# A change to a kernel

A Trainium2 kernel in raw Bass. Each change is traced through the code before it is run; then its result is given, and at the end why.

## The inputs

From the reference program:

~~~python
D_MODEL = 1024
BATCH = 1
SEQ = 512
DEPTH = 1
SSD_EXPAND = 2
SSD_D_INNER = SSD_EXPAND * D_MODEL
SSD_HEAD_DIM = 64
SSD_N_HEADS = SSD_D_INNER // SSD_HEAD_DIM
SSD_N_GROUPS = 4
SSD_HEADS_PER_GROUP = SSD_N_HEADS // SSD_N_GROUPS
SSD_D_STATE = 128
SSD_CONV_WIDTH = 4
SSD_CHUNK = 128
SSD_CONV_DIM = SSD_D_INNER + 2 * SSD_N_GROUPS * SSD_D_STATE
DT_MIN = 1e-3
DT_MAX = 1e-1
SC_WIDTH = D_MODEL
SC_CONV_WIDTH = 3
N_BRANCHES = 2
D_FF = 2816
FFN_CONV_WIDTH = 3
EPS = 1e-6
IN_SPLIT_SIZES = (SSD_D_INNER, SSD_CONV_DIM, SSD_N_HEADS,
                  SC_WIDTH, SC_WIDTH, SC_WIDTH, N_BRANCHES * D_MODEL)
D_IN_PROJ = sum(IN_SPLIT_SIZES)
HEAD_DIM = 64
MIX_WIDTH = D_MODEL
FOURIER_WIDTH = MIX_WIDTH // 2
ATTN_WIDTH = MIX_WIDTH - FOURIER_WIDTH
N_FOURIER_GROUPS = FOURIER_WIDTH // HEAD_DIM
N_SLOTS = ATTN_WIDTH // HEAD_DIM
DILATED_CONFIGS = ((128, 1), (512, 4), (2048, 16))
N_CFG = len(DILATED_CONFIGS)
N_ATTN_HEADS = N_SLOTS * N_CFG
NORM_EPS = 1e-6
def setup_inputs(seed=0):
    out = dict(first_inputs(seed))
    for name, value in second_inputs(seed + 1).items():
        if name != "x":
            out[name + "_2"] = value
    return out
def setup_inputs(seed=0):
    import zlib
    import numpy as np
    out = dict(_drawn_inputs(seed))
    spreads = {}
    factors = {'mix_post_g': 3.247,
     'ssd_conv_b': 8.0,
     'ssd_d': 4.335,
     'ssd_norm_g': 5.893,
     'ffn_pre_g': 2.853,
     'ffn_post_g': 3.795,
     'ffn_conv_b': 6.899,
     'norm_w_2': 6.819,
     'q_norm_w_2': 8.0,
     'k_norm_w_2': 8.0}
    for name, (base, spread) in spreads.items():
        noise = np.random.default_rng([zlib.crc32(name.encode()), seed]).standard_normal(out[name].shape)
        drawn = base * np.exp(spread * noise) if base else spread * noise
        out[name] = __import__('jax').numpy.asarray(drawn.astype(out[name].dtype))
    for name, factor in factors.items():
        out[name] = (out[name] * factor).astype(out[name].dtype)
    return out
~~~

## The kernel

This version passes the check below. Parts that the changes do not touch are left out, as marked.

~~~python
from contextlib import ExitStack
import numpy as np
import concourse.bass as bass
from concourse import mybir
ALU = mybir.AluOpType
ACT = mybir.ActivationFunctionType
AX = mybir.AxisListType
F32 = mybir.dt.float32
F32R = mybir.dt.float32r
P = 128
S = 512
NT = S // P
D = 1024
DB = D // P
KT = 8
UW = KT * P
# ... lines 17 to 47 left out
FIRST_BANKS = (7, 3, 0, 1, 2, 7)
# ... lines 49 to 63 left out
def build(nc, arrays):
    with ExitStack() as ctx:
# ... lines 66 to 145 left out
        ada0 = [at(f"ada0{b}", FREE + o * KB, [P, KT, 2 * P])
# ... lines 147 to 152 left out
        c_rep = g("c_rep", [P, KT, 32])
        dt_raw = g("dt_raw", [P, KT * SSD_HEADS])
# ... lines 155 to 217 left out
        ps = ctx.enter_context(nc.psum_tensor("ps", [P, 8, S], F32))
# ... lines 219 to 246 left out
        mod0_ready = sem("mod0_ready")
        x_turned = sem("x_turned")
        xn_ready = sem("xn_ready")
        hf_ready = sem("hf_ready")
        h_hi_ready = sem("h_hi_ready")
        h_lo_ready = sem("h_lo_ready")
# ... lines 253 to 287 left out
        def norm_sems(k):
            return {n: sem(f"n{k}_{n}") for n in
                    ("product", "squared", "root", "inverse", "scaled", "added", "rows", "turned",
                     "full_act", "full_dve", "hi", "lo")}
# ... lines 292 to 377 left out
        def home_of(u):
            return home.get(u, (pair_slots[u % 2], u - 1))
# ... lines 380 to 387 left out
        def _(sp):
# ... lines 389 to 394 left out
            def first_raw(u, hv):
                w, landed = slice(hv * S, (hv + 1) * S), (first_raw_in[u - 1], raw_landed[u % 4])[hv]
# ... lines 397 to 413 left out
            sp.dma_start(dt_raw[:], arrays["stream"][0, :, 0:KT * SSD_HEADS]).then_inc(dt_raw_in, 16)
# ... lines 415 to 451 left out
        def _(pool):
            def split(u, raw_slot, slot, landed):
                pool.wait_ge(raw_landed[raw_slot], landed)
                hi, lo = slot
                for hv in range(2):
                    w = slice(hv * S, (hv + 1) * S)
                    nc.gpsimd.tensor_scalar(hi[:, w], raw[:, raw_slot, w], 1.0, 1.0, ALU.mult,
                                            ALU.mult).then_inc(split_hi, 1)
                for hv in range(2):
                    w = slice(hv * S, (hv + 1) * S)
                    pool.wait_ge(split_hi, 2 * (u - 5) + hv + 1)
                    ins = nc.gpsimd.tensor_tensor(lo[:, w], raw[:, raw_slot, w], hi[:, w].bitcast(F32),
                                                  ALU.subtract)
                ins.then_inc(split_done, 1)
            def split_first(u, hv):
                (hi, lo), w = home_of(u)[0], slice(hv * S, (hv + 1) * S)
                pool.wait_ge((first_raw_in[u - 1], raw_landed[u % 4])[hv], 16)
                nc.gpsimd.tensor_scalar(hi[:, w], raw[:, u % 4, w], 1.0, 1.0, ALU.mult, ALU.mult).then_inc(first_hi, 1)
                pool.wait_ge(first_hi, 4 * hv + u)
                nc.gpsimd.tensor_tensor(lo[:, w], raw[:, u % 4, w], hi[:, w].bitcast(F32),
                                        ALU.subtract).then_inc((first_half, split_done)[hv], 1)
            nc.gpsimd.memset(ssd_acc[:], 0.0).then_inc(acc_cleared, 1)
            pool.wait_ge(setup, 1)
            for hv in range(2):
                for u in range(1, 5):
                    if u == 4 and hv == 0:
                        pool.wait_ge(mod0_formed, 1)
                        pool.wait_ge(h_lo_ready, 1)
                    if u == 1 and hv == 1:
                        pool.wait_ge(h_lo_ready, 2)
                    split_first(u, hv)
            for u in range(5, UNITS):
                slot, dead = home_of(u)
                pool.wait_ge(units_done, 1 + dead)
                if u == U_UP + 3:
                    pool.wait_ge(mix_steps, 1 + 4 * DB)
                split(u, u % 4, slot, 16 * ((u - 1) // 4 + 1))
        @block.tensor
        def _(pe):
            def unit(u, slot, bank, free=None, x_hi=h_hi, x_lo=h_lo, k0=0, tiles=KT, at_k=0, start=True,
                     stop=True, last=True, signal=None, each=None):
                if at_k == 0:
                    pe.wait_ge(split_done, u + 1)
                if free is not None:
                    pe.wait_ge(*free)
                hi, lo = pair_slots[slot] if isinstance(slot, int) else slot
                for k in range(tiles):
                    if each is not None:
                        pe.wait_ge(each[0], each[1] + each[2] * k)
                    w = slice((at_k + k) * P, (at_k + k + 1) * P)
                    nc.tensor.matmul(ps[:, bank], hi[:, w], x_hi[:, k0 + k],
                                     start=start and k == 0, stop=False)
                    nc.tensor.matmul(ps[:, bank], hi[:, w], x_lo[:, k0 + k], start=False, stop=False)
                    mm = nc.tensor.matmul(ps[:, bank], lo[:, w], x_hi[:, k0 + k],
                                          start=False, stop=stop and k == tiles - 1)
                if signal is not None:
                    mm.then_inc(signal, 1)
                elif last:
                    mm.then_inc(units_done, 1)
            def tiles(u, slot, bank, x_hi, x_lo, at_, of, ready=False, free=None, start=False, signal=None):
                if ready:
                    pe.wait_ge(split_done, u + 1)
                    pe.wait_ge(*free)
                for m, (t, k) in enumerate(zip(at_, of)):
                    w = slice(t * P, (t + 1) * P)
                    nc.tensor.matmul(ps[:, bank], w_hi[:, slot, w], x_hi[:, k], start=start and m == 0, stop=False)
                    nc.tensor.matmul(ps[:, bank], w_hi[:, slot, w], x_lo[:, k], start=False, stop=False)
                    mm = nc.tensor.matmul(ps[:, bank], w_lo[:, slot, w], x_hi[:, k], start=False,
                                          stop=signal is not None and m == len(of) - 1)
                if signal is not None:
                    mm.then_inc(signal, 1)
            def turn_x(b, t):
                return nc.tensor.transpose(ps[:, X_BANKS[b], t * P:(t + 1) * P], x_tok[:, t, b * P:(b + 1) * P], ident)
            def form_mod(b):
                pe.wait_ge(ada0_in[b], 16)
                if b == 0:
                    pe.wait_ge(c_spread, 1)
                else:
                    pe.wait_ge(mod0_copied, b)
                for k in range(KT):
                    strip = slice(32 * (k % 4), 32 * (k % 4) + 32)
                    mm = nc.tensor.matmul(ps[strip, 2, 0:2 * P], c_rep[:, k], ada0[b][:, k], start=(k < 4),
                                          stop=(k >= 4), skip_group_check=True)
                mm.then_inc(mod0_formed, 1)
            def turn_mod(b):
                pe.wait_ge(mod0_copied, b + 1)
                if b:
                    pe.wait_ge(mod0_ready, 2 * b - 1)
                for m in range(2):
# ... lines 541 to 547 stand in the diff
                        pe.wait_ge(first_half, u)
                        pe.wait_ge(*((root_copied, 1), (xn_ready, 2), (xn_ready, 3), (xn_ready, 4))[u - 1])
                    if k == 4:
                        pe.wait_ge(split_done, u + 1)
# ... lines 552 to 563 stand in the diff
                pe.wait_ge(xn_ready, DB)
                for k in range(KT):
                    strip = slice(32 * (k % 4), 32 * (k % 4) + 32)
                    mm = nc.tensor.matmul(ps[strip, DT_BANK], dt_raw[:, k * SSD_HEADS:(k + 1) * SSD_HEADS], hf[k][:],
                                          start=(k < 4), stop=(k >= 4), skip_group_check=True)
                mm.then_inc(units_done, 1)
            def keep_busy(n, bank=2):
                for _ in range(n):
                    nc.tensor.matmul(ps[:, bank, 2 * P:3 * P], ones[:], ones[:], start=True, stop=True)
            pe.wait_ge(setup, 1)
            keep_busy(9)
            pe.wait_ge(ident_in, 16)
            for t in range(NT):
                pe.wait_ge(x_in[t], 16)
                for b in range(5):
                    mm = turn_x(b, t)
                    if t == NT - 1:
                        mm.then_inc(x_turned, 1)
                if t < NT - 1:
                    keep_busy(2)
            def turn_late(b):
                pe.wait_ge(xn_ready, {5: 1, 6: 5, 7: 6}[b])
                for t in range(NT):
                    mm = turn_x(b, t)
                mm.then_inc(x_turned, 1)
            for t in range(NT):
                pe.wait_ge(root_formed, t + 1)
# ... lines 591 to 602 stand in the diff
            first_tiles(0, (4,))
            form_mod(2)
            first_tiles(1, (1,))
            turn_late(7)
            first_tiles(1, (2,))
            turn_mod(2)
            first_tiles(1, (3, 4))
            for k in range(2, KT - 1):
                form_mod(k + 1)
# ... lines 612 to 619 stand in the diff
                pe.wait_ge(xn_ready, DB)
                for c in range(NT):
                    mm = nc.tensor.matmul(ps[:, 5, c * SSD_HEADS:(c + 1) * SSD_HEADS], dtr[:, 0, c * P:(c + 1) * P],
                                          head_sum, start=True, stop=True)
                mm.then_inc(dt_turned, 1)
            def sum_dt():
                pe.wait_ge(dt_steps, 15)
                nc.tensor.matmul(ps[:, 5, P:2 * P], causal, dtw[:, 0], start=True, stop=True)
                for c in range(NT):
                    mm = nc.tensor.matmul(ps[0:SSD_HEADS, 4, c * P:(c + 1) * P],
                                          dtw[:, 0, c * SSD_HEADS:(c + 1) * SSD_HEADS], causal, start=True,
                                          stop=True)
                mm.then_inc(dt_turned, 1)
            def group_sums(g):
                pe.wait_ge(gate_steps, 1 + 16 * g + 7)
                pe.wait_ge(y_squared, 1 + 2 * g + 2)
                pe.wait_ge(setup, 7)
                nc.tensor.matmul(ps[:, 4], ones_r[:], xst_hi[:], start=True, stop=False)
                nc.tensor.matmul(ps[:, 4], ones_r[:], xst_lo[:], start=False, stop=True).then_inc(group_sum, 1)
            def y_half(u, slot, n, g, bank, free):
                if n == 0:
                    pe.wait_ge(gate_steps, 1 + 16 * g + 16)
                unit(u, slot, bank, free, y_hi, y_lo, tiles=4, at_k=4 * (n % 2),
                     signal=half_done if n % 2 == 0 else units_done)
            def group(g, first):
                def u_(s):
                    return U_GRP + s if first else U_NEXT + N_GRP * (g - 1) + s
                def conv(j):
                    bank = FIRST_BANKS[j] if first else UNIT_BANKS[j % 3]
                    if first:
                        free = {4: (mod0_copied, KT), 5: (conv_taps, 3)}[j]
                    elif j >= 3:
                        free = (conv_taps, 18 * g + 3 * (j - 3) + 3)
                    else:
                        free = ((evacuated, E_GRP + 6 * g), (sc_steps, 1 + 10 * g - 4), (sc_steps, 1 + 10 * g))[j]
                    unit(u_(j), home_of(u_(j))[0] if first else (1 + j) % 2, bank, free)
                def y(m):
                    for n in (2 * m, 2 * m + 1):
                        free = (conv_taps, 18 * g + 3 * (n + 3) + 3) if n < 3 else (acc_steps, 8 * (g - 1) + n - 2)
                        y_half(u_(6 + m), (1 + m) % 2, n, g - 1, UNIT_BANKS[n % 3], free)
                def z(b):
                    if b == 3:
                        free = (evacuated, E_GRP + 6 * g + 1)
                    elif first:
                        free = (conv_taps, 3 * (b + 1) + 3)
                    else:
                        free = (acc_steps, 8 * (g - 1) + b + 6)
                    unit(u_((6 if first else 10) + b), (1 + b) % 2, UNIT_BANKS[(b + 2) % 3], free)
                def sc(e):
                    free = ((evacuated, E_GRP + 6 * g + 2), (evacuated, E_GRP + 6 * g + 3),
                            (evacuated, E_GRP + 6 * g + 4), (evacuated, E_GRP + 6 * g + 5),
                            (sc_steps, 1 + 10 * g + 1), (sc_steps, 1 + 10 * g + 5))[e]
                    unit(u_((10 if first else 14) + e), (1 + e) % 2, UNIT_BANKS[e % 3], free)
                def turn(c):
                    pe.wait_ge(chunk_steps, 1 + CHUNKS * g + (CHUNK * (c - 1) + 4 if c else 0))
                    if c == 0:
                        pe.wait_ge(dt_tokens, 1)
                        pe.wait_ge(gate_steps, 1 + 16 * g)
                    cols = slice(c * P, (c + 1) * P)
                    pe.wait_ge(conv_out, 6 * g + 6)
                    nc.tensor.matmul(ps[:, 5, 0:P], BT[:, cols], CT[:, cols], start=True, stop=True)
                    if c < NT - 1:
                        nc.tensor.transpose(ps[:, 5, P:2 * P], BT[:, cols], ident)
                    for b in range(4):
                        mm = nc.tensor.transpose(ps[:, 4, b * P:(b + 1) * P], xcT[:, b, cols], ident)
                    mm.then_inc(chunk_inputs, 1)
                def state(c):
                    pe.wait_ge(chunk_steps, 1 + CHUNKS * g + CHUNK * c + 10)
                    pe.wait_ge(state_steps, 1 + 5 * g + (0, 1, 3)[c])
                    nc.tensor.matmul(ps[:, 7], bn_hi[:, c % 2], xst_hi[:], start=True, stop=False)
                    nc.tensor.matmul(ps[:, 7], bn_hi[:, c % 2], xst_lo[:], start=False, stop=False)
                    nc.tensor.matmul(ps[:, 7], bn_lo[:, c % 2], xst_hi[:], start=False, stop=True).then_inc(s_done, 1)
                def outputs(c):
                    pe.wait_ge(chunk_steps, 1 + CHUNKS * g + CHUNK * c + (7 if c < NT - 1 else 4))
                    pe.wait_ge(gate_steps, 1 + 16 * g + max(c - 1, 0))
                    if c:
                        pe.wait_ge(state_steps, 1 + 5 * g + (1, 3, 5)[c - 1])
                    for h in range(HEADS_G):
                        rows, hc = slice(64 * (h % 2), 64 * (h % 2) + 64), slice(h * HP, (h + 1) * HP)
                        out = ps[rows, 6 - 4 * (c % 2), (h // 2) * P:(h // 2 + 1) * P]
# ... lines 700 to 747 left out
            for i, part in enumerate(MIX_PARTS):
                u = U_MIX + i
                if part == LAST_Y:
                    for n in (n_y, n_y + 1):
                        y_half(u, home_of(u)[0], n, GROUPS - 1, UNIT_BANKS[len(frees) % 3], frees[-3])
# ... lines 753 to 758 left out
                unit(u, home_of(u)[0], UNIT_BANKS[len(frees) % 3], frees[-3], sc_hi if sc else h_hi, sc_lo if sc else h_lo)
# ... lines 760 to 768 left out
            def one_class(r, u, x_hi, x_lo, first, last):
                q = slice(r * P, (r + 1) * P)
                hi, lo = home_of(u)[0]
                for hv in range(2):
                    out, w = ps[:, 2 * r + hv], slice(hv * S, (hv + 1) * S)
                    nc.tensor.matmul(out, x_hi[:, q], hi[:, w], start=first, stop=False)
                    nc.tensor.matmul(out, x_hi[:, q], lo[:, w], start=False, stop=False)
                    mm = nc.tensor.matmul(out, x_lo[:, q], hi[:, w], start=False, stop=last)
# ... lines 777 to 783 left out
            def two_classes(u, bank, pair, n, ks=range(KT)):
                if pair == 0 and ks[0] == 0:
                    pe.wait_ge(split_done, u + 1)
                cols = slice(2 * pair * P, 2 * (pair + 1) * P)
                hi, lo = home_of(u)[0]
                for k in ks:
                    if k % 4 == 0:
                        pe.wait_ge(n["lo"], ((3, 4), (6, 8))[pair][k // 4])
                    w = slice(k * P, (k + 1) * P)
                    nc.tensor.matmul(ps[:, bank, cols], hi[:, w], h_hi[:, k, cols],
                                     start=(pair == 0 and k == 0), stop=False, skip_group_check=True)
                    nc.tensor.matmul(ps[:, bank, cols], hi[:, w], h_lo[:, k, cols], start=False, stop=False,
                                     skip_group_check=True)
                    mm = nc.tensor.matmul(ps[:, bank, cols], lo[:, w], h_hi[:, k, cols], start=False,
                                          stop=(k == KT - 1), skip_group_check=True)
                if pair and ks[-1] == KT - 1:
                    mm.then_inc(units_done, 1)
            def across_norm(n, u, operands, units, banks, then):
# ... lines 802 to 824 left out
                two_classes(units + 2, banks[2], 0, n, range(4, KT))
                two_classes(units + 3, banks[3], 0, n)
                for m in range(AHEAD):
                    two_classes(units + m, banks[m], 1, n, range(4))
                    then(m)
                    two_classes(units + m, banks[m], 1, n, range(4, KT))
# ... lines 831 to 901 left out
            def token_transform(a):
                pe.wait_ge(fv_ready, 2 * a + 2)
                odd = ps[:, 7, 2 * P:S]
                for t in (1, 3):
                    cols = slice((t - 1) * P, (t + 1) * P)
                    nc.tensor.matmul(odd, fv[:, t, 0:P], dft[:, 0, cols], start=(t == 1), stop=False)
                    nc.tensor.matmul(odd, fv[:, t, P:2 * P], dft[:, 1, cols], start=False, stop=(t == 3))
                for n, t in enumerate((0, 2)):
                    out, cols = ps[:, 7, n * P:(n + 1) * P], slice((4 + n) * P, (5 + n) * P)
# ... lines 911 to 913 left out
            def scores(a, r):
                q = slice(r * P, (r + 1) * P)
                if r == 0:
                    pe.wait_ge(qk_moved, 5 * (a + 1))
                    pe.wait_ge(biased, 1 + 8 * a)
                    for cfg in range(1, CFG):
                        for h in range(2):
                            rows = slice(64 * h, 64 * h + 64)
                            nc.tensor.matmul(ps[:, 2 + h, (cfg + 1) * P:(cfg + 2) * P], qk[rows, cfg, q],
                                             qk[rows, 2 + cfg, q], start=True, stop=True, skip_group_check=True)
                else:
                    for cfg in range(1, CFG):
                        for t in range(NT):
                            strip = slice(32 * t, 32 * t + 32)
                            for h in range(2):
                                rows = slice(64 * h, 64 * h + 64)
# ... lines 930 to 932 left out
                for t in range(NT):
                    strip = slice(32 * t, 32 * t + 32)
                    for h in range(2):
                        rows = slice(64 * h, 64 * h + 64)
# ... lines 937 to 946 left out
            def attend(a, r):
# ... lines 948 to 953 left out
                for cfg in range(1, CFG):
                    for h in range(2):
                        rows = slice(64 * h, 64 * h + 64)
# ... lines 957 to 962 left out
            def attend_near(a):
                for t in range(NT):
                    for m in range(2):
                        for h in range(2):
                            rows = slice(64 * h, 64 * h + 64)
# ... lines 968 to 995 left out
            def out_tile(n, t):
# ... lines 997 to 1009 left out
                slot, q, w = u % 2, slice(t * P, (t + 1) * P), slice(at_, at_ + S)
# ... lines 1011 to 1052 left out
            hi, lo = last_slot
            for hv in range(2):
                w = slice(hv * S, (hv + 1) * S)
                for t in range(NT):
                    out, q = ps[:, LAST_BANKS[hv][t]], slice(t * P, (t + 1) * P)
                    if hv == 0 and t == 0:
                        pe.wait_ge(out_added, NT)
                    nc.tensor.matmul(out, yo_hi[:, 7, q], hi[:, w], start=(hv == 0), stop=False)
                    nc.tensor.matmul(out, yo_hi[:, 7, q], lo[:, w], start=False, stop=False)
                    nc.tensor.matmul(out, yo_lo[:, 7, q], hi[:, w], start=False,
                                     stop=True).then_inc(out_sums, 1)
        @block.scalar
        def _(act):
# ... lines 1066 to 1080 left out
            for b in range(DB):
# ... lines 1082 to 1092 left out
                act.wait_ge(xn_ready, b + 1)
# ... lines 1094 to 1099 left out
            def group(g, first):
# ... lines 1101 to 1110 left out
                def bias_in(j):
# ... lines 1112 to 1114 left out
                    bank = ps[:, FIRST_BANKS[j] if first else UNIT_BANKS[j % 3]]
# ... lines 1116 to 1268 left out
            def norm(n, unit_no, then, scale, shift):
# ... lines 1270 to 1292 left out
                def hi(r, hv):
                    act.wait_ge(n["full_act" if hv else "full_dve"], r + 1)
                    A(h_hi[:, 4 * hv:4 * hv + 4, r * P:(r + 1) * P],
                      hn[:, r % 2, hv * S:(hv + 1) * S].rearrange("p (b i) -> p b i", b=4),
                      ACT.Copy).then_inc(n["hi"], 1)
# ... lines 1298 to 1302 left out
                hi(0, 0)
                hi(0, 1)
                product(2, 4)
                full(1)
                hi(1, 0)
                hi(1, 1)
# ... lines 1309 to 1313 left out
                hi(2, 0)
                hi(3, 0)
                hi(2, 1)
                hi(3, 1)
# ... lines 1318 to 1320 left out
            def up_round(i):
# ... lines 1322 to 1330 left out
                def hi(p):
# ... lines 1332 to 1337 left out
                hi(0)
                tap_in(3)
                silu(1)
                hi(1)
# ... lines 1342 to 1463 left out
            for hv in range(2):
                cols = slice(hv * S, (hv + 1) * S)
# ... lines 1466 to 1476 left out
            for hv in range(2):
                for t in range(NT):
                    cols = slice(hv * S, (hv + 1) * S)
# ... lines 1480 to 1483 left out
        def _(dve):
# ... lines 1485 to 1491 left out
            V.tensor_copy(c_rep[:], small[:, 0:8].unsqueeze(2).broadcast_to([P, KT, 32])).then_inc(c_spread, 1)
# ... lines 1493 to 1504 left out
            def scale_x(b):
                dve.wait_ge(x_turned, b + 1)
                TT(xn[:, b], ps[:, X_BANKS[b]], roots_by_token[:], ALU.mult).then_inc(xn_ready, 1)
            def first_h(b):
                dve.wait_ge(mod0_ready, 2 * b + 2)
                TS(hf[b][:], xn[:, b], coef[:, 0, b:b + 1], mod[:, b:b + 1], ALU.mult, ALU.add).then_inc(hf_ready, 1)
                dve.wait_ge(hf_ready, b + 1)
                dve.wait_ge(h_hi_ready, b + 1)
                TT(h_lo[:, b], hf[b][:], h_hi[:, b].bitcast(F32), ALU.subtract).then_inc(h_lo_ready, 1)
# ... lines 1514 to 1590 left out
            def group(g, first):
# ... lines 1592 to 1594 left out
                def taps(j):
                    dve.wait_ge(conv_biased, 6 * g + j + 1)
                    bank = FIRST_BANKS[j] if first else UNIT_BANKS[j % 3]
# ... lines 1598 to 1808 left out
            def norm(n, m, scale, shift):
# ... lines 1810 to 1831 left out
                def lo(r, hv, hi_no):
                    dve.wait_ge(n["hi"], hi_no)
                    at_ = (slice(None), slice(4 * hv, 4 * hv + 4), slice(r * P, (r + 1) * P))
# ... lines 1835 to 1860 left out
            def up_round(i):
                for p in range(2):
                    for j in (2 * p, 2 * p + 1):
                        dve.wait_ge(evacuated, E_UP + 4 * i + j + 1)
                        for k, late in ((1, 1), (0, 2)):
# ... lines 1866 to 1868 left out
                            same, before = slice(late * P, S), slice(0, S - late * P)
# ... lines 1870 to 2013 left out
def lay_out(i):
# ... lines 2015 to 2026 left out
    units.append(np.concatenate([dt.reshape(KT, P, SSD_HEADS).transpose(1, 0, 2).reshape(P, KT * SSD_HEADS),
                                 zero((P, UW - KT * SSD_HEADS), np.float32)], 1))
# ... lines 2029 to 2115 left out
    return {
        "stream": stream,
        "ada_first": f["ada_w"][0].reshape(KT, P, 6, DB, P)[:, :, :2].transpose(3, 1, 0, 2, 4).reshape(DB, P, 2 * KT * P),
# ... lines 2119 to 2138 left out
~~~

## The check

Each version is built for the chip and then run in the instruction-level simulator with its race detector on. The run must end, and the outputs must be finite and agree with the reference within bounds. A version can fail by a data race, a semaphore race, a deadlock, NaN or inf, wrong values, a read of memory that it has not written, or a refusal by the build. The simulator fills memory that was never written with NaN and refuses most reads of bytes that still belong to an earlier tile.

## Change 1, to the kernel above

~~~diff
--- before.py
+++ after.py
@@ -541,7 +541,7 @@
                     mm = nc.tensor.matmul(ps[:, 4, 2 * b + m:2 * b + m + 1], mod0_rows[:, b % 2, m * P:(m + 1) * P],
                                           eps[:, 2:3], start=True, stop=True)
                 mm.then_inc(mod0_sums, 1)
-            def first_tiles(k, us):
+            def first_high(k, us):
                 pe.wait_ge(h_hi_ready, k + 1)
                 for u in us:
                     if k == 0:
@@ -552,12 +552,18 @@
                     (hi, lo), out, w = home_of(u)[0], ps[:, FIRST_BANKS[u - 1]], slice(k * P, (k + 1) * P)
                     nc.tensor.matmul(out, hi[:, w], h_hi[:, k], start=(k == 0), stop=False, skip_group_check=True)
                     nc.tensor.matmul(out, lo[:, w], h_hi[:, k], start=False, stop=False, skip_group_check=True)
-                    if u == us[0]:
-                        pe.wait_ge(h_lo_ready, k + 1)
+            def first_low(k, us):
+                pe.wait_ge(h_lo_ready, k + 1)
+                for u in us:
+                    hi, out, w = home_of(u)[0][0], ps[:, FIRST_BANKS[u - 1]], slice(k * P, (k + 1) * P)
                     mm = nc.tensor.matmul(out, hi[:, w], h_lo[:, k], start=False, stop=(k == KT - 1),
                                           skip_group_check=True)
                     if k == KT - 1:
                         mm.then_inc(units_done, 1)
+            def first_tiles(k, us):
+                for u in us:
+                    first_high(k, (u,))
+                    first_low(k, (u,))
             def dt_tiles():
                 pe.wait_ge(h_lo_ready, KT)
                 pe.wait_ge(dt_raw_in, 16)
@@ -591,12 +597,12 @@
                 mm = nc.tensor.matmul(ps[:, 7, t * P:(t + 1) * P], ones[:], root_diag[:, t], start=True, stop=True)
             mm.then_inc(root_spread, 1)
             form_mod(0)
+            turn_mod(0)
             turn_late(5)
-            turn_mod(0)
-            keep_busy(6, 7)
-            first_tiles(0, (1,))
             form_mod(1)
-            first_tiles(0, (2,))
+            keep_busy(2, 7)
+            first_high(0, (1, 2))
+            first_low(0, (1, 2))
             turn_mod(1)
             first_tiles(0, (3,))
             turn_late(6)
@@ -612,8 +618,10 @@
                 first_tiles(k, (1, 2))
                 turn_mod(k + 1)
                 first_tiles(k, (3, 4))
+            first_high(KT - 1, (1, 2))
             dt_tiles()
-            first_tiles(KT - 1, (1, 2, 3, 4))
+            first_low(KT - 1, (1, 2))
+            first_tiles(KT - 1, (3, 4))
             pe.wait_ge(tab_in, 16)
             def turn_dt():
                 pe.wait_ge(evacuated, 1)
~~~

### Trace

1. The hunks, in order.
- Hunk 1 renames `first_tiles` to `first_high`.
- Hunk 2 moves the `h_lo` matmul, its `h_lo_ready` wait and the `units_done` increment into `first_low`. A new `first_tiles` calls both per unit. Banks come from `FIRST_BANKS`: u=1 gives 7, u=2 gives 3, u=3 gives 0, u=4 gives 1.
- Hunk 3 puts `turn_mod(0)` (bank 4) ahead of `turn_late(5)` and moves `form_mod(1)` (bank 2) up. `keep_busy(6, 7)` becomes `keep_busy(2, 7)` and follows `form_mod(1)`. Units 1 and 2 at k=0 run both highs, then both lows.
- Hunk 4 puts `first_high(7, (1, 2))` ahead of `dt_tiles()` (bank `DT_BANK`, `units_done`), with the rest after it.

2. The split functions. Each unit and k still gets hi·h_hi, lo·h_hi and hi·h_lo. `start=(k == 0)` sits on the first matmul of `first_high`, and `stop` on the matmul of `first_low` at k=7. `home_of(u)[0][0]` is the same `hi` that `(hi, lo)` unpacked. `first_low` waits `h_lo_ready >= k + 1` on every call, which is more often than the old `u == us[0]` test. It has no weight wait, but `first_high` for the same u always precedes it and holds `first_half >= u` at k=0 and `split_done >= u + 1` at k=4. Shapes and engines are unchanged.

3. Does the interleaving at k=0 break an accumulation group? The order is: bank 7 start, bank 7 add, bank 3 start, bank 3 add, bank 7 add, bank 3 add. The Trainium skill, "PSUM — Partial Sum Buffer", states that a first matmul clears the written-bits only of the bank that holds its output. The start on bank 3 therefore leaves the bits of bank 7 set, and the sums come out as before.

4. Does `keep_busy(2, 7)` disturb bank 7? It writes `ps[:, 7, 256:384]` with `start=True`, still ahead of unit 1's `start=True` matmul over all 512 columns, which overwrites it. The same bank holds the spread roots from `ps[:, 7, t * P:(t + 1) * P]`, and another engine must copy them out first. In the old order, the PE waits between `root_spread` and `keep_busy` were `ada0_in[0]`, `c_spread`, `xn_ready >= 1` and `mod0_copied >= 1`. All four still precede it in the new order, joined by `ada0_in[1]`. `xn_ready >= 1` comes from `scale_x(0)`, which reads `roots_by_token`. The copy into `roots_by_token` is in lines left out. The set of guards has only grown.

5. Can `turn_mod(0)` ahead of `turn_late(5)` deadlock? `turn_mod(0)` waits only `mod0_copied >= 1`, since `if b:` skips `mod0_ready`. A cycle needs the copier to wait on `x_turned >= 6`, which `turn_late(5)` gives, before it raises `mod0_copied` to 1. On the DVE that wait is `scale_x(5)`, which gives `xn_ready` 6. The copier's position is in lines left out. The printed old order does show that `h_hi_ready >= 1` needed nothing beyond `turn_mod(0)` and `turn_late(5)`, and both still precede `first_high(0, ...)`.

6. Does `turn_mod(0)` now race on bank 4? It writes `ps[:, 4, 0:2]` and has lost the guard `xn_ready >= 1` that `turn_late(5)` used to put ahead of it. This matters only if bank 4 holds turned x or root sums. `X_BANKS` is left out, so its use is worked out from the waits.
- Units 2, 3, 4 start in banks 3, 0, 1 behind `xn_ready` 2, 3, 4. This fits `X_BANKS[1..3]` = 3, 0, 1.
- `turn_late(5)` waits `xn_ready >= 1`, so block 5 reuses the bank of block 0. Block 6 reuses that of block 4 (`xn_ready >= 5`), and block 7 that of block 5 (`xn_ready >= 6`).
- Bank 2 belongs to `keep_busy` and `form_mod`, and bank 7 to the roots. Blocks 0 and 4 take two of banks 4, 5, 6.
- In the passing order, `turn_mod(1)` and `turn_mod(2)` write bank 4 while blocks 5, 6 and 7 occupy both late banks, and they write columns 2 to 5 that a turned block would own. Bank 4 therefore fits neither late bank, which leaves 5 and 6.

The lost guard protected a bank that `turn_mod` does not touch. The printed root matmuls write bank 7, not bank 4.

7. `form_mod(1)` moved earlier. It rewrites `ps[strip, 2, 0:256]` behind `mod0_copied >= 1`, so the copy of block 0 has left bank 2. It reads `ada0[1]` behind `ada0_in[1] >= 16` and `c_rep` behind the earlier `c_spread`. `mod0_formed` counts 1, 2, ... in the same order. Its reader copies into `mod0_rows[:, 1]`, a different half from the one `turn_mod(0)` read, and `turn_mod(0)` is still issued first. The DMA that raises `ada0_in[1]` is in lines left out. The old order reached this wait after unit 1's k=0 matmuls, which carried no increment. No other engine could therefore have depended on them.

8. Is unit 2 ahead of unit 1's low part a cycle? PE waits `first_half >= 2` and `xn_ready >= 2` before `h_lo_ready >= 1`. The pool raises `first_half` for u=1, 2, 3 before its first wait on `mod0_formed` and `h_lo_ready`, which comes at u=4. In the old order the PE increments ahead of `xn_ready >= 2` were `root_spread` 1, `mod0_formed` 2, `x_turned` 6 and `mod0_sums` 1. The new order issues exactly these before that wait. Every value is reachable.

9. The tail. `units_done` was raised by `dt_tiles` (increment 1), then by units 1 to 4 (increments 2 to 5). In the new order `first_high(7, (1, 2))` increments nothing, `dt_tiles` gives increment 1, `first_low(7, (1, 2))` gives increments 2 and 3, and `first_tiles(7, (3, 4))` gives increments 4 and 5. The pool's `units_done >= 1 + dead` keeps its meaning. The Trainium skill, "TensorE: Matmul & The Clock Gate", states that matmuls start and end in program order, so the increment on a unit's last matmul covers its earlier ones. `first_high(7, ...)` waits `h_hi_ready >= 8`. No PE increment lay between the old `first_tiles(6, (3, 4))` and that point except the one in `dt_tiles`, and `dt_tiles` itself waits `h_lo_ready >= 8`, which `first_h(7)` raises only after `h_hi_ready >= 8`.

10. Can the `start=(k < 4)` of `dt_tiles` clear an open group? The passing order already ran it between k=6 and k=7 of units 1 to 4, while banks 7, 3, 0, 1 held partial sums. Correct results there require `DT_BANK` to be none of them. The extra partial sums in banks 7 and 3 are thus out of its reach.

11. Forecast. No fault follows from the printed lines: the products, flags and semaphore counts are preserved. The riskiest new access is `turn_mod(0)` writing bank 4 without `xn_ready >= 1`. It is closed by `pe.wait_ge(mod0_copied, b + 1)` for its input and by the bank assignment that the `turn_late` waits imply. The remaining doubts are the unprinted `X_BANKS` (a possible race) and the copier's order (a possible deadlock). The version is expected to pass.

Verdict before the run: it passes the check (chance of passing: 85 in 100).

### Result

The version failed with a data race.

~~~text
RaceCondition: Single-core race (core 0)
READ(xn_95) without proper synchronization with prior op WRITE(xn_95) which is DVE instruction #16, but this READ is only synchronized with DVE instructions through #15.
Prior Instruction I-9318 : DVE TensorTensor wait:S[x_turned]>=1 out=[dt.float32@xn_95_set:[[4096, 128], [1, 512]]] in=[dt.float32@ps_set+2560:[[4096, 128], [1, 512]], dt.float32@roots_by_token_123_set:[[512, 128], [1, 512]]] op=AluOpType.mult  update:S[xn_ready]++1
Current Instruction I-9324 : DVE TensorScalarPtr wait:S[mod0_ready]>=2 out=[dt.float32@hf0_105_set:[[512, 128], [1, 512]]] in=[dt.float32@xn_95_set:[[4096, 128], [1, 512]], dt.float32@coef_53_set:[[32, 128], [1, 1]], dt.float32@mod_52_set:[[48, 128], [1, 1]]] op0=AluOpType.mult reverse0=False op1=AluOpType.add reverse1=False apply_transpose=False is_tensor_scalar_addr=False is_scalar_tensor_tensor=False is_tensor_tensor_scan=False negate_second_output=False  update:S[hf_ready]++1
~~~

## Trying a fix

The READ is `first_h(0)`: its `TS` into `hf[0]` reads `xn[:, 0]` behind `mod0_ready >= 2` only. The WRITE, DVE instruction 16, is `scale_x(0)`, which waits `x_turned >= 1` and raises `xn_ready`. Both run on the DVE, but queue order does not make the write visible. Before the change, `turn_late(5)` made the PE wait `xn_ready >= 1` before `turn_mod(0)` raised `mod0_sums`, which likely led to `mod0_ready` 2. Moving `turn_mod(0)` ahead of `turn_late(5)` removed that indirect order. `turn_mod(1)` still follows `xn_ready >= 2`. A repair must order the read after `xn_ready >= b + 1`. A wait in `first_h` does so for every block and keeps the early `turn_mod(0)`; a PE wait before it would undo the move.

~~~diff
--- before.py
+++ after.py
@@ -1515,4 +1515,5 @@
                 TT(xn[:, b], ps[:, X_BANKS[b]], roots_by_token[:], ALU.mult).then_inc(xn_ready, 1)
             def first_h(b):
+                dve.wait_ge(xn_ready, b + 1)
                 dve.wait_ge(mod0_ready, 2 * b + 2)
                 TS(hf[b][:], xn[:, b], coef[:, 0, b:b + 1], mod[:, b:b + 1], ALU.mult, ALU.add).then_inc(hf_ready, 1)
~~~

`scale_x(b)` raises `xn_ready` to `b + 1`, so the new wait covers the write of `xn[:, b]` directly. The reported write is already ahead of the read in the DVE stream, so no cycle arises there; later blocks likely keep that order. No count changes. The remaining risk is another left-out access that relied on `turn_mod(0)` following `turn_late(5)`, such as one behind `mod0_sums` or `mod0_ready`, which this first fault may have hidden. Chance of passing: 85 in 100.

The patched version passed the check.

The pass confirms that the missing order on `xn` failed the check and shows no second fault; the patched version was not run on a chip. The patch cures the fault and keeps the whole change. For block 1 the wait likely repeats an order that the PE wait `xn_ready >= 2` ahead of `turn_mod(1)` gives. "a PE wait before it would undo the move" is false: `turn_mod(0)` would still precede the transposes of `turn_late(5)`. "likely led" marks a guess at left-out lines.

## Why change 1 failed

The deciding rule is that a read after a write on the DVE, as here, needs a semaphore wait or an explicit drain. The Trainium skill, "VectorE: DVE Perf Modes", reports stale reads on trn2 between consecutive DVE instructions without a semaphore. Before the change, the wait in `turn_late(5)` likely protected `xn`; the lines that lead from `mod0_sums` to `mod0_ready` are not printed. Harm on a chip is unsettled: that page says one intervening DVE instruction removes the stale read, and those between these two are not printed.

The trace in hindsight. Step 6 found the lost guard, "has lost the guard `xn_ready >= 1`", then narrowed it: "This matters only if bank 4 holds turned x or root sums." That "only" is false: it assumed that a wait protects only the memory of the next instruction. The wait also ordered everything downstream of `mm.then_inc(mod0_sums, 1)`.

No step opened `first_h` for its read of `xn[:, b]`. The failing version's printed lines show no `xn_ready` wait there, while `scale_x` writes `xn` on the same engine. That called for asking what carried the order.

The bank deduction agrees with the message: `ps_set+2560` is 5 × 512, so block 0 is in bank 5. One ground of it is false: `turn_mod(1)` is issued before `turn_late(6)` and `turn_late(7)`, so it does not write while blocks 6 and 7 are in the banks; `turn_mod(2)`, which follows both, carries the deduction. Step 6's sentence "The lost guard protected a bank that `turn_mod` does not touch" is still incomplete, since the guard also covered `xn`. Step 11's "No fault follows from the printed lines" missed this read, and the `mod0_copied` wait it cites says nothing about `xn`. Its remaining doubts, `X_BANKS` and the copier's order, leave out the buffer that failed. The semaphore counts in steps 8 and 9 hold.

To carry over. When a reorder moves a semaphore increment ahead of a wait on the same queue, follow that increment to its waiters on other engines and check each buffer they read for an order that only the passed-over wait supplied. Include a read after a write on one engine, as with `xn` on the DVE.
